# A change to a kernel

A Trainium2 kernel in raw Bass. Each change is traced through the code before it is run; then its result is given, and at the end why.

## The inputs

From the reference program:

~~~python
D_MODEL = 1024
BATCH = 1
SEQ = 1024
DEPTH = 1
CHUNK = 64
Q_BLOCK = 128
EPS = 1e-6
MIX_WIDTH = D_MODEL
SB_HEAD_DIM = 64
SB_HEADS = (MIX_WIDTH // 2) // SB_HEAD_DIM
SB_WIDTH = SB_HEADS * SB_HEAD_DIM
MLA_V = 64
MLA_HEADS = (MIX_WIDTH - SB_WIDTH) // MLA_V
MLA_WIDTH = MLA_HEADS * MLA_V
MLA_NOPE = 64
MLA_ROPE = 32
MLA_Q_RANK = 384
MLA_KV_RANK = 256
ROPE_THETA = 10000.0
IN_SPLITS = (SB_WIDTH, SB_WIDTH, SB_WIDTH, MLA_Q_RANK, MLA_KV_RANK, MLA_ROPE)
IN_WIDTH = sum(IN_SPLITS)
MEM_TOKENS = 256
MEM_HEADS = 4
MEM_HEAD_DIM = D_MODEL // MEM_HEADS
N_GROUPS = 4
EXPERTS_PER_GROUP = 4
N_EXPERTS = N_GROUPS * EXPERTS_PER_GROUP
EXPERT_TOP_K = 2
EXPERT_FF = 512
kernel_name = "hybrid_stickbreak_mla_mem_hmoe_layer"
~~~

The reference program's inputs, by name, type and shape:

~~~text
x: float32 [1, 1024, 1024]
mem: float32 [1, 256, 1024]
positions: int32 [1, 1024]
norm_mix_g: float32 [1024]
w_in: float32 [1024, 2208]
mla_q_norm_g: float32 [384]
w_uq: float32 [384, 768]
mla_kv_norm_g: float32 [256]
w_ukv: float32 [256, 1024]
mla_qn_g: float32 [64]
mla_qr_g: float32 [32]
mla_kn_g: float32 [64]
mla_kr_g: float32 [32]
sb_out_g: float32 [512]
mla_out_g: float32 [512]
w_o: float32 [1024, 1024]
norm_mem_g: float32 [1024]
mem_src_g: float32 [1024]
w_mq: float32 [1024, 1024]
w_mkv: float32 [1024, 2048]
mem_qhead_g: float32 [256]
mem_khead_g: float32 [256]
w_mo: float32 [1024, 1024]
norm_moe_g: float32 [1024]
w_group: float32 [1024, 4]
b_group: float32 [4]
w_router: float32 [1024, 16]
b_router: float32 [16]
w_gate: float32 [16, 1024, 512]
w_up: float32 [16, 1024, 512]
w_down: float32 [16, 512, 1024]
~~~

## The kernel

This version passes the check below. Parts that the changes do not touch are left out, as marked.

~~~python
import math
import numpy as np
import concourse.bass as bass
from concourse import mybir
from contextlib import ExitStack
F32 = mybir.dt.float32
F32R = mybir.dt.float32r
BF16 = mybir.dt.bfloat16
I32 = mybir.dt.int32
ACT = mybir.ActivationFunctionType
ALU = mybir.AluOpType
AX = mybir.AxisListType
P = 128
SEQ, DM, MEM = 1024, 1024, 256
T, DC, MT = SEQ // P, DM // P, MEM // P
EPS = 1e-6
HEADS, HD = 8, 64
PAIRS = HEADS // 2
NOPE, ROPE = 64, 32
QK = NOPE + ROPE
HALF = ROPE // 2
QR, KVR = 384, 256
SBW = HEADS * HD
MLA0 = 3 * SBW
MLAW = QR + KVR + ROPE
# ... lines 26 to 30 left out
GRP = 4
UNITS = {"sb": [(p, g) for g in (1, 0) for p in range(PAIRS)], "mla": [(p, g) for g in (0, 1) for p in range(PAIRS)]}
N_UNITS = 2 * PAIRS
ROWS = 2 * GRP
# ... lines 35 to 38 left out
class Steps:
    def __init__(self, eng, own):
        self.eng, self.own, self.counts, self.last = eng, own, {}, None
    def __call__(self, ins, sem=None):
        sem = self.own if sem is None else sem
# ... lines 44 to 46 left out
    def settle(self):
        self.eng.wait_ge(*self.last)
def blocks(kind, u):
    return GRP * (UNITS[kind][u][1] + 1)
GROUPS = (("w_v", 2 * SBW, SBW), ("w_q", 0, SBW), ("w_k", SBW, SBW), ("w_cq", MLA0, QR), ("w_ckv", MLA0 + QR, KVR + ROPE),
# ... lines 52 to 60 left out
def row(kind, n):
    u, k = divmod(n, ROWS)
# ... lines 63 to 76 left out
def late_heads(u, j):
    return ("kf", "qf")[j] if u == PAIRS - 1 and j in (0, 1) else None
# ... lines 79 to 82 left out
def transposition_rounds():
    rounds = []
    def add(kind, key, engine, n=2):
# ... lines 86 to 104 left out
    for i in range(T - 1):
        add("kf", i, "act")
        add("qf", i, "act")
# ... lines 108 to 135 left out
def moe_layer(nc, x, mem, positions, norm_mix_g, w_in, mla_q_norm_g, w_uq, mla_kv_norm_g, w_ukv,
# ... lines 137 to 144 left out
    for _, engine in ROUNDS:
# ... lines 146 to 153 left out
    with ctx:
        def sem(name):
            return ctx.enter_context(nc.semaphore(name))
# ... lines 157 to 217 left out
        mqT_h = cut(16384, HEADS, SEQ)
        mkT_h = cut(24576, HEADS, SEQ)
        v_mla = cut(32768, T, SBW)
        w_q = cut(12288, 3, HEADS * QK)
        w_kv = ((cut(14592, 512), cut(15104, 512)), (cut(15616, 512), junk[:, 0:512]))
        sq_q = cut(36864, 2, HEADS, QK)
        sq_k = cut(38400, 2, HEADS, NOPE)
        qfs = (cut(41216, HEADS, QK), cut(41984, HEADS, QK), cut(39424, HEADS, QK))
        kfs = (cut(42752, HEADS, QK), cut(43520, HEADS, QK), cut(40192, HEADS, QK))
# ... lines 227 to 284 left out
        before = small("before", [P, P])
        ones = small("ones", [P, P])
        cos = small("cos", [P, T, HALF])
        sin = small("sin", [P, T, HALF])
        rtmp = small("rtmp", [P, 5, P])
        mix_sum = rtmp[:, 0:2, :]
        lane = rtmp[:, 2, :]
        slot_no = rtmp[:, 3, 0:TAB]
        pos_i = small("pos_i", [P, T], I32)
        posf = small("posf", [P, T])
        invf = small("invf", [P, HALF])
# ... lines 296 to 298 left out
        gq96 = small("gq96", [P, QK])
        gk96 = small("gk96", [P, QK])
# ... lines 301 to 304 left out
        kr_all = rtmp[:, 3:5, :].rearrange("p a (b c) -> p (a b) c", c=ROPE)
# ... lines 306 to 308 left out
        mst = small("mst", [P, 32])
        rst = small("rst", [P, 32])
        nwt = small("nwt", [P, 32])
# ... lines 312 to 328 left out
        m2_last = mst[:, 2 * T:2 * T + 2]
# ... lines 330 to 333 left out
        strips = rtmp[:, 0, :]
        choose = rtmp[:, 1, 0:NG + NE]
# ... lines 336 to 344 left out
        posk = small("posk", [P, 2, T], I32)
        adr = small("adr", [P, 2, 2 * T], I32)
# ... lines 347 to 350 left out
        nums = small("nums", [P, 2 * NE], I32)
        eidt = small("eidt", [P, SLOTS], I32)
        newt = small("newt", [P, SLOTS], I32)
        ends_i = small("ends_i", [P, NE], I32)
        idx_all = over("idx_all", I32, 9216, TAB, 2)
        idx = small("idx", [P, 2], I32)
# ... lines 357 to 365 left out
        s_gcol = sem("mem_gain_loaded")
        s_ang = sem("angles_ready")
        s_rot = sem("rotary_tables_ready")
        s_const = sem("constants_made")
        s_xin = [sem(f"input_tile_loaded{i}") for i in range(XIN)]
        s_mem = [sem(f"mem_tile_loaded{i}") for i in range(MT)]
        s_w0 = [sem(f"w_v_part_loaded{i}") for i in range(4)]
        s_wld = [[sem(f"weight_group_loaded{b}{i}") for i in range(2)] for b in range(2)]
        s_wh = sem("weight_group_high_ready")
        s_wl = sem("weight_group_rest_ready")
        s_sq = sem("mean_square_ready")
        s_rr = sem("rstd_ready")
        s_xn = sem("input_tile_normed")
        s_t = sem("transposition_bank_full")
        s_te = {"act": sem("transposition_bank_emptied_by_act"), "dve": sem("transposition_bank_emptied_by_dve")}
        s_hh = sem("normed_input_high_ready")
        s_mkn = sem("mem_k_normed")
        s_spill = sem("mem_k_spilled")
        s_vspill = sem("mem_v_times_w_mo_spilled")
        s_wmo = [sem(f"w_mo_loaded{h}") for h in range(MH)]
        s_mk1 = sem("mem_k_reloaded")
        s_vw = sem("value_rows_written")
        s_va = sem("values_moved_by_a_row")
        s_vd = sem("value_differences_ready")
        s_pr = sem("projection_product")
        s_pc = {"act": sem("projection_copied_by_act"), "dve": sem("projection_copied_by_dve")}
        s_s = sem("sb_scores_full")
        s_f = sem("sb_fail_ready")
        s_fm = sem("sb_fail_masked")
        s_w = sem("sb_weights_ready")
        s_pv = sem("sb_value_product")
        s_o = sem("sb_output_copied")
        s_wuq = sem("w_uq_loaded")
        s_cr = sem("mla_down_rstd")
        s_red = sem("mla_squares_summed")
# ... lines 401 to 406 stand in the diff
        s_pn = sem("mla_probabilities_ready")
        s_mpv = sem("mla_value_product")
        s_mo = sem("mla_output_copied")
        s_wo = sem("w_o_loaded")
        s_wmq = [sem(f"w_mq_loaded{c}") for c in range(DC)]
        s_woh = sem("w_o_high_ready")
        s_wol = sem("w_o_rest_ready")
        s_wqh = sem("w_mq_high_ready")
        s_wql = sem("w_mq_rest_ready")
        s_mvo = [sem(f"mvo_reloaded{i}") for i in range(4)]
        s_mvh = sem("mvo_high_ready")
        s_mvl = sem("mvo_rest_ready")
        s_moeg = sem("moe_gain_loaded")
        s_x = [sem(f"x_tile_loaded{i}") for i in range(2)]
        s_mxh = sem("mix_high_ready")
        s_mxl = sem("mix_rest_ready")
        s_mxq = sem("mix_squared")
        s_msq = sem("mixed_squares")
        s_om = sem("mix_product")
        s_h1 = sem("half_of_mix_added")
        s_h1q = sem("h1_mean_square")
        s_hth1 = sem("h1T_high_ready")
        s_mph = sem("mem_probs_high_ready")
        s_msc = sem("mem_scores_full")
        s_mnb = sem("mem_maximum_ready")
        s_me = sem("mem_exp_ready")
        s_mp = sem("mem_probabilities_ready")
        s_mqf = sem("mem_query_first_half")
        s_cho = sem("choice_of_strips_made")
        s_mq = sem("mem_query_product")
        s_mqo = sem("mem_query_copied")
        s_mqs = sem("mem_query_scale_ready")
        s_mop = sem("mem_output_product")
        s_h2 = sem("h2_ready")
        s_h2q = sem("h2_mean_square")
# ... lines 442 to 502 left out
        def scores_of(kind, n):
            if kind == "mla" and n < ROWS * PAIRS:
# ... lines 505 to 507 left out
        def _(sp):
# ... lines 509 to 535 left out
            with nc.allow_non_contiguous_dma(reason="small gain vectors laid along the partitions"):
                for dst, src in ((gmh[:, 0:2], mem_qhead_g.rearrange("(c p) -> p c", p=P)),
# ... lines 538 to 540 left out
                                 (gk96[0:NOPE, 0:1], mla_kn_g.rearrange("(p c) -> p c", c=1)),
                                 (gq96[:, NOPE:QK], mla_qr_g.partition_broadcast(P)),
                                 (gk96[0:NOPE, 1:2], mla_qn_g.rearrange("(p c) -> p c", c=1)),
                                 (gk96[:, NOPE:QK], mla_kr_g.partition_broadcast(P)),
# ... lines 545 to 582 left out
            sp.dma_start(w_q, chunks(w_uq, 0, HEADS * QK)).then_inc(s_wuq, 16)
# ... lines 584 to 588 left out
            for h in range(HEADS):
                sp.wait_ge(s_ms, ROWS * (PAIRS + h // 2 + 1))
# ... lines 591 to 637 left out
            sp.wait_ge(s_ya, all_added)
            sp.sem_inc(s_end, 1)
            sp.wait_ge(s_ys, FIRST_ROWS)
        @block.gpsimd
        def _(pool):
            do = Steps(pool, s_pool)
            INV = (np.float32(THETA) ** (-(np.arange(HALF, dtype=np.float32) * np.float32(2.0) / np.float32(ROPE)))).astype(np.float32)
            do(pool.memset(ident[:, :], 0.0))
            do(pool.memset(ones[:, :], 1.0))
            for j in range(HALF):
                do(pool.memset(invf[:, j:j + 1], float(INV[j])))
            do.settle()
            do(pool.affine_select(out=ident[:, :], in_=ident[:, :], compare_op=ALU.not_equal, fill=1.0,
                                  base=0, pattern=[[-1, P]], channel_multiplier=1))
            do(pool.affine_select(out=before[:, :], in_=ones[:, :], compare_op=ALU.is_gt, fill=0.0,
                                  base=0, pattern=[[1, P]], channel_multiplier=-1))
            do(pool.iota(nums[:, 0:NE], pattern=[[1, NE]], base=0, channel_multiplier=0))
            do(pool.iota(nums[:, NE:NE + T - 1], pattern=[[P, T - 1]], base=P, channel_multiplier=0))
            do(pool.iota(nums[:, NE + T:NE + 2 * T], pattern=[[P, T]], base=0, channel_multiplier=1))
            do(pool.iota(eidt[:, :], pattern=[[1, SLOTS]], base=0, channel_multiplier=0))
            do.settle()
            do(pool.tensor_copy(tie4[:, :], nums[:, 0:EG]))
            do(pool.tensor_copy(thr[:, :], nums[:, NE:NE + T - 1]))
            do(pool.tensor_copy(tokf[:, :], nums[:, NE + T:NE + 2 * T]))
            do(pool.tensor_copy(slotf[:, :], eidt[:, :]))
            do.settle()
            do(pool.tensor_scalar(tok1[:, :], tokf[:, :], 1.0, None, ALU.add))
            do(pool.tensor_scalar(tie4[:, :], tie4[:, :], -1.0, float(EG), ALU.mult, ALU.add))
            do(pool.tensor_scalar(pad_row[:, :], tokf[:, 0:1], float(SEQ + 1), None, ALU.add))
            do(pool.memset(v_ahead[0:1, 0, :], 0.0))
            do(pool.memset(tiny[:, :], 0.0), s_const)
            for n in range(ROWS * N_UNITS):
                u, r, a = row("sb", n)
                t = GRP * UNITS["sb"][u][1] + r
                block_ = f_sb[:, n % FAILS, t * P:(t + 1) * P]
# ... lines 673 to 678 stand in the diff
            do.settle()
            do(pool.tensor_copy(lane, whole), s_lane)
            do(pool.tensor_copy(slot_no, whole[:, 0:TAB]), s_lane)
            pool.wait_ge(s_idx, 1)
            pool.wait_ge(s_tnd, 16 * T)
            pool.wait_ge(s_ys, FIRST_ROWS)
            def pick(column, n):
                pool.tensor_copy(idx[:, 0:n], idx_all[:, column, 0:n].rearrange("p a b -> p (a b)")).then_inc(s_ic, 1)
            def fetch(token):
                pool.indirect_dma_start(out=xg, out_offset=None, in_=tn_dram,
                                        in_offset=bass.IndirectOffsetOnAxis(ap=token, axis=0)).then_inc(s_xg, 16)
            def add_rows():
                pool.indirect_dma_start(out=out2, out_offset=bass.IndirectOffsetOnAxis(ap=idx[:, 1:2], axis=0),
                                        in_=ysb, in_offset=None, bounds_check=SEQ - 1, oob_is_err=False,
                                        compute_op=ALU.add).then_inc(s_ya, 16)
            fetch(idx_all[:, 0, 0:1])
            pool.wait_ge(s_xt, 2)
            fetch(idx_all[:, 1, 0:1])
            pool.wait_ge(s_plan, 1)
            n_slots = pool.value_load(ends_i[0:1, NE - 1:NE], min_val=NE, max_val=SLOTS - 1)
            pool.sem_inc(s_yf, 1)
            with pool.Fori(0, n_slots) as s:
                column = pool.snap(s + 2)
                pool.wait_ge(s_xt, 2 * s + 4)
                pick(bass.ds(column, 1), 2)
                pool.wait_ge(s_ic, s + 1)
                pool.sem_inc(s_go, 1)
                fetch(idx[:, 0:1])
                pool.wait_ge(s_yo, 2 * s + 2)
                pool.sem_inc(s_go, 1)
                add_rows()
                pool.wait_ge(s_ya, 16 * s + 16)
                pool.sem_inc(s_yf, 1)
            all_fetched = pool.snap(16 * n_slots + 32)
            all_split = pool.snap(2 * n_slots + 2)
# ... lines 714 to 717 left out
        def _(act):
# ... lines 719 to 726 left out
            def squares(n):
# ... lines 728 to 733 left out
                do.settle()
# ... lines 735 to 757 left out
            def mean_square(src, n, to):
                do(act.activation(junk_b[:, 0:n], src, ACT.Square, scale=n ** -0.5, accum_out=mst[:, to:to + 1]))
                do.settle()
            def down_taken(g, i):
# ... lines 762 to 765 left out
                else:
                    mean_square(src[:, 0:KVR], KVR, T + i)
                    mean_square(src[:, KVR:KVR + ROPE], ROPE, 2 * T + i)
                    do(act.activation(cn_kv[:, i % 2, :], src[:, 0:KVR], ACT.Copy))
                    do(act.activation(kr_all[:, i, :], src[:, KVR:KVR + ROPE], ACT.Copy), s_pc["act"])
# ... lines 771 to 859 left out
            for dst, src in ((sin, rtmp[:, 0, :]), (cos, rtmp[:, 1, :])):
# ... lines 861 to 882 left out
            def spread(kind, bufs, u, j, a, s_done):
                i = ROUND[kind, u, j, a]
                k = round_number(kind, u, j, a)
                lo = P * max(0, j - GRP * UNITS[kind][u][1])
                if k >= 4:
                    act.wait_ge(s_done, k - 3)
                empty((kind, u, j, a), bufs[:, k % 4, lo:512], bank(i % 2)[:, lo:512])
# ... lines 890 to 892 left out
            def attention(kind, bufs, s_done, one):
                for n in range(ROWS):
# ... lines 895 to 898 left out
                    if kind == "mla" and n in (1, 3):
                        up_turned("kf" if n == 1 else "qf", T - 2)
# ... lines 901 to 903 left out
                for u in range(N_UNITS):
# ... lines 905 to 911 left out
                    for j in range(-1, blocks(kind, u)):
                        if j >= 0:
                            for a in range(2):
                                spread(kind, bufs, u, j, a, s_done)
                        if kind == "mla" and j >= 0 and late_heads(u, j):
                            up_turned(late_heads(u, j), T - 1)
                        for k in steps.get(j, ()) if more else ():
                            one(ROWS * (u + 1) + k)
# ... lines 920 to 927 left out
            def up_turned(kind, i):
                for half in range(2):
                    j = ROUND[(kind, i, half)]
                    act.wait_ge(s_t, j + 1)
                    do(act.activation((mkT_h if kind == "kf" else mqT_h)[0:QK, 4 * half:4 * half + 4, i * P:(i + 1) * P],
                                      bank(j % 2)[0:QK, :].rearrange("p (a b) -> p a b", a=4), ACT.Copy,
                                      scale=gk96[0:QK, 0:1] if kind == "kf" else 1.0), s_te["act"])
            for i in range(T):
                if i < T:
                    rq, rkv = crst[:, i:i + 1], crst[:, T + i:T + i + 1]
                    qf, kf = qfs[i % 3], kfs[i % 3]
                    act.wait_ge(s_p3, 2 * i + 1)
                    if i >= 2:
                        act.wait_ge(s_red, i - 1)
                    if i >= 3:
                        act.wait_ge(s_t, ROUND[("kf", i - 3, 1)] + 1)
                    for half in range(2):
                        hs = slice(4 * half, 4 * half + 4)
                        kv = bank(6 + half).rearrange("p (a b) -> p a b", a=4)
                        do(act.activation(sq_k[:, i % 2, hs, :], kv[:, :, 0:NOPE], ACT.Square, scale=rkv))
                        do(act.activation(kf[:, hs, 0:NOPE], kv[:, :, 0:NOPE], ACT.Copy, scale=rkv))
                        do(act.activation(v_mla[:, i, 4 * half * HD:(4 * half + 4) * HD].rearrange("p (a b) -> p a b", a=4),
                                          kv[:, :, NOPE:NOPE + HD], ACT.Copy, scale=rkv), s_q3 if half else None)
                if i >= 2:
                    up_turned("kf", i - 2)
                if i < T:
                    act.wait_ge(s_p3, 2 * i + 2)
                    if i >= 3:
                        act.wait_ge(s_t, ROUND[("qf", i - 3, 1)] + 1)
                    for half in range(2):
                        hs = slice(4 * half, 4 * half + 4)
                        src = bank(4 + half)[:, 0:4 * QK].rearrange("p (a b) -> p a b", a=4)
                        do(act.activation(sq_q[:, i % 2, hs, :], src, ACT.Square, scale=rq))
                        do(act.activation(qf[:, hs, :], src, ACT.Copy, scale=rq), s_q3 if half else None)
                if i >= 2:
                    up_turned("qf", i - 2)
            def exps(n):
# ... lines 965 to 972 left out
                do(act.activation(p_row(u, r, a)[:, 0:L], scores_of("mla", n)[:, 0:L], ACT.Exp, scale=QK ** -0.5,
# ... lines 974 to 982 left out
            def wide(key2, dst, sem_=None):
                for half in range(2):
                    i = ROUND[(*key2, half)]
                    act.wait_ge(s_t, i + 1)
                    do(act.activation(dst[:, 4 * half:4 * half + 4, :].rearrange("p a b -> p (a b)"), bank(i % 2), ACT.Copy),
                       sem_ if sem_ is not None else s_te["act"])
            def mean_square_of(j, to, sem_):
                do(act.activation(junk_b[:, 0:DM].rearrange("p (a b) -> p a b", a=DC), mixT[:, :, tile_of(j)],
                                  ACT.Square, scale=DM ** -0.5, accum_out=to), sem_)
                do.settle()
# ... lines 993 to 1002 left out
            for j in range(T):
# ... lines 1004 to 1010 left out
                if j >= 2:
                    act.wait_ge(s_h1, 2 * (j - 1))
                    mean_square_of(j - 2, mst[:, j - 2:j - 1], s_h1q)
# ... lines 1014 to 1016 left out
            for j in (T - 2, T - 1):
                act.wait_ge(s_h1, 2 * (j + 1))
                mean_square_of(j, mst[:, j:j + 1], s_h1q)
            def query_squares(j, half):
                act.wait_ge((s_mqf, s_mq)[half], j + 1)
                for h in (2 * half, 2 * half + 1):
                    do(act.activation(junk_b[:, 0:MHD], pair(1)[:, MHD * h:MHD * (h + 1)], ACT.Square,
                                      scale=MHD ** -0.5, accum_out=m4[:, h:h + 1]))
                    do.settle()
# ... lines 1026 to 1080 left out
            def last_squares(half):
# ... lines 1082 to 1085 left out
                do.settle()
# ... lines 1087 to 1126 left out
        def _(dve):
            do = Steps(dve, s_dve)
            def one(ins, sem_=None):
                do(ins, sem_)
                do.settle()
            def rsqrt(y, v, sem_=None):
                n = v.shape[-1]
                w = nwt[:, 0:n]
                one(dve.tensor_scalar(w.bitcast(I32), v.bitcast(I32), 1, None, ALU.logical_shift_right))
                one(dve.tensor_scalar(y.bitcast(I32), w.bitcast(I32), -1.0, float(0x5F3759DF), ALU.mult, ALU.add))
# ... lines 1137 to 1147 left out
                one(dve.tensor_tensor(y, y, w, ALU.mult), sem_)
            def rotate(v, cos_, sin_):
                n = v.shape[1]
                a, b = v[:, :, 0:HALF], v[:, :, HALF:ROPE]
                t0, t1, t2 = (rtmp[:, i, 0:n * HALF].rearrange("p (a b) -> p a b", a=n) for i in range(3))
# ... lines 1153 to 1155 left out
                do(dve.tensor_tensor(a, t0, t1, ALU.subtract))
                one(dve.tensor_tensor(b, b, cos_, ALU.mult))
                one(dve.tensor_tensor(b, b, t2, ALU.add))
            def rstds(pair_):
                dve.wait_ge(s_sq, 2 * pair_ + 2)
                c = slice(2 * pair_, 2 * pair_ + 2)
                one(dve.tensor_scalar(ms[:, c], ms[:, c], EPS, None, ALU.add))
                rsqrt(rr[:, c], ms[:, c], s_rr)
            def input_rest(key, split_):
                for half in range(2):
# ... lines 1166 to 1168 left out
                    do(dve.tensor_tensor(split_[1][v], bank(i % 2).rearrange("p (a b) -> p a b", a=4),
                                         split_[0][v].bitcast(F32), ALU.subtract), s_te["dve"])
            def weight_rest(g, ks=range(DC)):
                gain = gx if g < IN_GROUPS else gmem
                for k in ks:
                    dve.wait_ge(s_wh, DC * g + k + 1)
                    do(dve.scalar_tensor_tensor(out=w_split[g][1][:, k, :], in0=w_raw[g][:, k, :], scalar=gain[:, k:k + 1],
                                                in1=w_split[g][0][:, k, :].bitcast(F32), op0=ALU.mult, op1=ALU.subtract), s_wl)
# ... lines 1177 to 1184 left out
            def angles():
# ... lines 1186 to 1188 left out
                ang, cyc, tmp = rtmp[:, 0, :], rtmp[:, 1, :], rtmp[:, 2, :]
                a3 = ang.rearrange("p (a b) -> p a b", a=T)
                one(dve.tensor_tensor(a3, posf[:, :].unsqueeze(2).to_broadcast([P, T, HALF]),
                                      invf[:, :].unsqueeze(1).to_broadcast([P, T, HALF]), ALU.mult))
                one(dve.tensor_scalar(tmp, ang, 1.0 / (2 * math.pi), None, ALU.mult))
                one(dve.tensor_copy(cyc.bitcast(I32), tmp))
                one(dve.tensor_copy(tmp, cyc.bitcast(I32)))
# ... lines 1196 to 1198 left out
                PI = float(np.nextafter(np.float32(math.pi), np.float32(0)))
                def wrap(v, w, sem_=None):
# ... lines 1201 to 1204 left out
                    one(dve.tensor_scalar(v, v, PI, -PI, ALU.min, ALU.max), sem_)
# ... lines 1206 to 1235 left out
            for i in range(T):
# ... lines 1237 to 1239 left out
                do(dve.tensor_tensor(v_sb[:, i, :], v_ahead[:, i, :], v_sb[:, i, :], ALU.subtract), s_vd)
# ... lines 1241 to 1251 left out
            do(dve.memset(gk96[NOPE:QK, 0:1], 1.0))
            do(dve.tensor_tensor(gk96[0:NOPE, 0:1], gk96[0:NOPE, 0:1], gk96[0:NOPE, 1:2], ALU.mult))
            one(dve.tensor_tensor(gmh[:, 0:2], gmh[:, 0:2], gmh[:, 2:4], ALU.mult))
            dve.wait_ge(*copied(FIRST_OF[IN_GROUPS + 2] - 1))
            one(dve.tensor_scalar(mst[:, :], mst[:, :], EPS, None, ALU.add))
            rsqrt(rst[:, :], mst[:, :])
            for j in range(MT):
                c = slice(3 * T + MH * j, 3 * T + MH * j + MH)
                kv = k_raw[:, j, :].rearrange("p (a b) -> p a b", a=MH)
                do(dve.tensor_tensor(kv, kv, rst[:, c].unsqueeze(2).to_broadcast([P, MH, MHD]), ALU.mult), s_mkn)
            one(dve.tensor_copy(crst[:, :], rst[:, 0:3 * T]), s_cr)
# ... lines 1263 to 1267 left out
                    do(dve.tensor_copy(mvT[:, 4 * (g - 7) + i, :], product_bank(m)[:, 0:MEM]), s_pc["dve"])
            mem_values_taken(7)
            dve.wait_ge(s_rot, 2)
            one(dve.tensor_tensor(kr_all, kr_all, crst[:, 2 * T:3 * T].unsqueeze(2).to_broadcast([P, T, ROPE]), ALU.mult))
            one(dve.tensor_tensor(kr_all, kr_all, gk96[:, NOPE:QK].unsqueeze(1).to_broadcast([P, T, ROPE]), ALU.mult))
            rotate(kr_all, cos[:, :, :], sin[:, :, :])
            one(dve.tensor_copy(posf[:, :], pos_i[:, :]), s_cr)
            mem_values_taken(8)
            def out_rows(kind, u, s_prod, s_copied, chunk0):
                p, g = UNITS[kind][u]
                dve.wait_ge(s_prod, prod_count(kind, u))
                dst, src = mixT[:, chunk0 + p, 512 * g:512 * (g + 1)], bank(6 + u % 2)
                if kind == "sb":
                    last = v_lastT[:, p, GRP * g:GRP * g + GRP].unsqueeze(2).to_broadcast([P, GRP, P])
                    do(dve.tensor_tensor(dst.rearrange("p (a b) -> p a b", a=GRP), src.rearrange("p (a b) -> p a b", a=GRP),
                                         last, ALU.add), s_copied)
                else:
                    do(dve.tensor_copy(dst, src), s_copied)
            dve.wait_ge(s_te["act"], EMPTIED[ROUND["last_values", 0, 0]][1])
            for n in range(ROWS * N_UNITS):
                u, r, a = row("sb", n)
                L = P * (GRP * UNITS["sb"][u][1] + r + 1)
                dve.wait_ge(s_fm, n + 1)
                before_ = u - 1 if last_row("sb", r) else u - 2
                if n == ROWS:
                    dve.wait_ge(s_pr, len(PRODUCTS))
                if before_ >= 0:
                    dve.wait_ge(s_t, LAST["sb", before_] + 1)
                do(dve.tensor_tensor_scan(w_row(u, r, a)[:, 0:L][:, ::-1], f_sb[:, n % FAILS, 0:L][:, ::-1],
                                          tiny.to_broadcast([P, L]), 1.0, ALU.mult, ALU.add), s_w)
                if u >= 2 and n % ROWS == 1:
                    if u == 2:
                        dve.wait_ge(s_vspill, 16 * DC)
                    out_rows("sb", u - 2, s_pv, s_o, 0)
            for u in range(N_UNITS - 2, N_UNITS):
# ... lines 1303 to 1313 stand in the diff
                rsqrt(rst[:, 8:32], mst[:, 8:32])
            def heads_made(t):
                qf, kf = qfs[t % 3], kfs[t % 3]
                def spread(c, n):
                    return rst[:, c:c + HEADS].unsqueeze(2).to_broadcast([P, HEADS, n])
                rope = qf[:, :, NOPE:QK]
                do(dve.tensor_tensor(qf[:, :, 0:NOPE], qf[:, :, 0:NOPE], spread(8, NOPE), ALU.mult))
                do(dve.tensor_tensor(kf[:, :, 0:NOPE], kf[:, :, 0:NOPE], spread(24, NOPE), ALU.mult))
                one(dve.tensor_tensor(rope, rope, spread(16, ROPE), ALU.mult))
                one(dve.tensor_tensor(rope, rope, gq96[:, NOPE:QK].unsqueeze(1).to_broadcast([P, HEADS, ROPE]), ALU.mult))
                rotate(rope, cos[:, t, :].unsqueeze(1).to_broadcast([P, HEADS, HALF]),
                       sin[:, t, :].unsqueeze(1).to_broadcast([P, HEADS, HALF]))
                do(dve.tensor_copy(kf[:, :, NOPE:QK], kr_all[:, t, :].unsqueeze(1).to_broadcast([P, HEADS, ROPE])), s_qkf)
            for t in range(T - 1):
                head_roots(t)
                heads_made(t)
            def maximum(n):
                u, r, a = row("mla", n)
                L = P * (GRP * UNITS["mla"][u][1] + r + 1)
                src = scores_of("mla", n)
                dve.wait_ge(s_ms, n + 1)
                one(dve.memset(src[0:64, L - 64:L], -1e30))
                one(dve.tensor_reduce(mx[:, n % 4:n % 4 + 1], src[:, 0:L], AX.X, ALU.max))
                do(dve.tensor_scalar(nb[:, n % 4:n % 4 + 1], mx[:, n % 4:n % 4 + 1], -(QK ** -0.5), None, ALU.mult), s_nb)
            def scale_rows(n):
                u, r, a = row("mla", n)
                L = P * (GRP * UNITS["mla"][u][1] + r + 1)
                dve.wait_ge(s_e, n + 1)
                one(dve.reciprocal(ri[:, n % 4:n % 4 + 1], rs[:, n % 4:n % 4 + 1]))
                probs = p_row(u, r, a)[:, 0:L]
                do(dve.tensor_scalar(probs, probs, ri[:, n % 4:n % 4 + 1], None, ALU.mult), s_pn)
            def w_o_rest(u):
                for c in range(2 * (u - PAIRS), 2 * (u - PAIRS) + 2):
                    dve.wait_ge(s_woh, c + 1)
                    do(dve.scalar_tensor_tensor(out=wo_split[1][:, c, :], in0=wo_raw[:, c, :], scalar=gmix[:, c:c + 1],
                                                in1=wo_split[0][:, c, :].bitcast(F32), op0=ALU.mult, op1=ALU.subtract), s_wol)
            def maxima(n):
                L = P * (row("mla", n)[1] + 1)
                src = psum[:, 2 + n % 4:4 + n % 4, :]
                both = slice(n % 4, n % 4 + 2)
                dve.wait_ge(s_ms, n + 2)
                one(dve.memset(src[0:64, :, L - 64:L], -1e30))
                one(dve.tensor_reduce(mx[:, both], src[:, :, 0:L], AX.X, ALU.max))
                dve.tensor_scalar(nb[:, both], mx[:, both], -(QK ** -0.5), None, ALU.mult).then_inc(s_nb, 2)
            def scale_both(n):
                both = slice(n % 4, n % 4 + 2)
                dve.wait_ge(s_e, n + 2)
                one(dve.reciprocal(ri[:, both], rs[:, both]))
                for k in (n, n + 1):
                    u, r, a = row("mla", k)
                    probs = p_row(u, r, a)[:, 0:P * (r + 1)]
# ... lines 1365 to 1378 stand in the diff
                maximum(n)
                if n % ROWS >= 1:
                    scale_rows(n - 1)
                if n % ROWS == ROWS - 1:
                    scale_rows(n)
                if n % ROWS == 1:
                    out_rows("mla", n // ROWS - 2, s_mpv, s_mo, 4)
                if n >= ROWS * (PAIRS + 2) and n % ROWS == 3:
                    w_o_rest(n // ROWS - 2)
            def rest(s, part, steps):
                n = (DC if part < 2 else FC) // PARTS
                for c in steps:
                    k = slice(n * c, n * c + n)
                    dve.wait_ge(s_hi[part], PARTS * s + c + 1)
                    ins = dve.tensor_tensor(split[part][1][:, k, :], stage[part][:, k, :],
                                            split[part][0][:, k, :].bitcast(F32), ALU.subtract)
                    if c % 2:
                        ins.then_inc(s_lo[part], 1)
            def tile_of(j):
                return slice(ORDER[j] * P, (ORDER[j] + 1) * P)
            def turned_rest(key, dst, ready, n):
                for half in range(2):
                    i = ROUND[(*key, half)]
                    dve.wait_ge(ready, 2 * n + half + 1)
                    v = slice(4 * half, 4 * half + 4)
                    do(dve.tensor_tensor(dst[1][:, v, :], bank(i % 2).rearrange("p (a b) -> p a b", a=4),
                                         dst[0][:, v, :].bitcast(F32), ALU.subtract), s_te["dve"])
            def mix_rest(j):
                dve.wait_ge(s_mxh, j + 1)
                do(dve.tensor_tensor(mix_of(1, j), mixT[:, :, tile_of(j)], mix_of(0, j).bitcast(F32), ALU.subtract), s_mxl)
            def mixed_squares(j):
                dve.wait_ge(s_mxq, j + 1)
                do(dve.tensor_reduce(mix_sum, mix_sqs[min(j, 1)].rearrange("p (g c) t -> p g t c", g=2), AX.X, ALU.add), s_msq)
            def part_bank(n):
                return out_pair(n).rearrange("p (a b) -> p a b", a=DC)
# ... lines 1414 to 1420 left out
            for j in range(T):
# ... lines 1422 to 1425 left out
                one(dve.tensor_scalar(st2[:, :], bank(i_ % 2)[:, 0:2], 1.0 / SBW, EPS, ALU.mult, ALU.add), s_te["dve"])
# ... lines 1427 to 1441 left out
                do(dve.scalar_tensor_tensor(out=wmq_split[1][:, j, :], in0=wmq_raw[:, j, :], scalar=ghq[:, j:j + 1],
                                            in1=wmq_split[0][:, j, :].bitcast(F32), op0=ALU.mult, op1=ALU.subtract), s_wql)
            r1, r1sq = rst[:, 0:T], rst[:, T:2 * T]
            def query_scale(j):
                dve.wait_ge(s_mqo, 2 * j + 2)
                one(dve.tensor_scalar(v4[:, :], m4[:, :], r1sq[:, j:j + 1], EPS, ALU.mult, ALU.add))
# ... lines 1448 to 1453 left out
            def moe_input(j):
                dve.wait_ge(s_h2q, j + 1)
                one(dve.tensor_scalar(m2[:, :], m2[:, :], EPS, None, ALU.add))
# ... lines 1457 to 1470 left out
            one(dve.tensor_scalar(r1sq, mst[:, 0:T], EPS, None, ALU.add))
            rsqrt(r1, r1sq)
            one(dve.tensor_tensor(r1sq, r1, r1, ALU.mult))
            def mvo_rest(cs):
                for c in cs:
                    dve.wait_ge(s_mvh, c + 1)
                    do(dve.tensor_tensor(mvo_split[1][:, c, :], mvo_raw[:, c, :], mvo_split[0][:, c, :].bitcast(F32),
                                         ALU.subtract), s_mvl)
# ... lines 1479 to 1482 left out
            do(dve.tensor_tensor(wr[:, :, :], wr[:, :, :], gmoe[:, :].unsqueeze(2).to_broadcast([P, DC, NG + NE]), ALU.mult),
# ... lines 1484 to 1488 left out
            def softmax_maximum(j):
                dve.wait_ge(s_msc, j + 1)
                one(dve.tensor_reduce(mmx[:, :], pair(2).rearrange("p (a b) -> p a b", a=MH), AX.X, ALU.max))
                one(dve.tensor_tensor(mmx[:, :], mmx[:, :], sc[:, :], ALU.mult))
                do(dve.tensor_scalar(mnb[:, :], mmx[:, :], -1.0, None, ALU.mult), s_mnb)
            def probabilities(j, v):
                dve.wait_ge(s_me, MH * (j + 1))
                one(dve.reciprocal(mri[:, :], mrs[:, :]))
                do(dve.tensor_tensor(v, v, mri[:, :].unsqueeze(2).to_broadcast([P, MH, MEM]), ALU.mult), s_mp)
# ... lines 1498 to 1515 left out
            do(dve.tensor_copy(marks[:, T, :], tiny[:, 0:1].to_broadcast([P, NE])))
# ... lines 1517 to 1540 left out
            one(dve.tensor_scalar(m2[:, :], m2_last[:, 0:1], m2_last[:, 1:2], EPS, ALU.add, ALU.add))
            rsqrt(rt2[:, :], m2[:, :], s_rt)
            logits(T - 1)
            do.settle()
            gl = lg[:, :, 0:NG]
            def over(v, n):
                return v.unsqueeze(2).to_broadcast([P, T, n])
            def along(v, n=T):
                return v.unsqueeze(1).to_broadcast([P, n, v.shape[-1]])
            gmax, low, top1, top2 = (rsm[:, c, :] for c in range(4))
            def first_of(best, values, mark_):
                one(dve.tensor_tensor(eq, values, over(best, EG), ALU.is_equal))
                one(dve.tensor_tensor(eq, eq, along(tie4[:, :]), ALU.mult))
                one(dve.tensor_reduce(low, eq, AX.X, ALU.max))
                one(dve.tensor_tensor(mark_, eq, over(low, EG), ALU.is_equal))
            def outer(dst, group, expert):
                return dve.tensor_tensor(dst.rearrange("p t (g e) -> p t g e", g=NG), group.unsqueeze(3).to_broadcast([P, T, NG, EG]),
                                         expert.unsqueeze(2).to_broadcast([P, T, NG, EG]), ALU.mult)
            one(dve.tensor_reduce(gmax, gl, AX.X, ALU.max))
            first_of(gmax, gl, og)
            one(dve.tensor_tensor(by_group.rearrange("p (t e) g -> p t e g", t=T),
                                  lg[:, :, NG:NG + NE].rearrange("p t (g e) -> p t e g", g=NG),
                                  og.unsqueeze(2).to_broadcast([P, T, EG, NG]), ALU.mult))
            one(dve.tensor_reduce(sel.rearrange("p t e -> p (t e)"), by_group, AX.X, ALU.add))
            one(dve.tensor_reduce(top1, sel, AX.X, ALU.max))
            first_of(top1, sel, o1)
            one(dve.scalar_tensor_tensor(out=sel2, in0=o1, scalar=-3e38, in1=sel, op0=ALU.mult, op1=ALU.add))
            one(dve.tensor_reduce(top2, sel2, AX.X, ALU.max))
# ... lines 1569 to 1571 left out
            do(dve.tensor_tensor(s4[:, 1, :, :], gl, over(gmax, NG), ALU.subtract))
            one(dve.tensor_tensor(rsm[:, 7, :], top2, top1, ALU.subtract), s_lgd)
# ... lines 1574 to 1579 left out
            one(dve.tensor_tensor(above, total.unsqueeze(2).to_broadcast([P, NE, T - 1]), along(thr[:, :], NE), ALU.is_gt))
            one(dve.tensor_reduce(extra, above, AX.X, ALU.add))
            one(dve.tensor_tensor_scan(ends, ones[:, 0:NE], extra, 0.0, ALU.add, ALU.add))
            one(dve.scalar_tensor_tensor(out=place, in0=along(ends_0[:, 0:NE]), scalar=float(P), in1=ranks,
                                         op0=ALU.mult, op1=ALU.add), s_te["dve"])
            one(dve.tensor_tensor(picked.rearrange("p (c t) e -> p c t e", c=2), mark.rearrange("p (c t) e -> p c t e", c=2),
                                  place.unsqueeze(1).to_broadcast([P, 2, T, NE]), ALU.mult))
            flat = posk[:, :, :].rearrange("p c t -> p (c t)")
            one(dve.tensor_reduce(rsm[:, 13:15, :].rearrange("p c t -> p (c t)"), picked, AX.X, ALU.add))
            one(dve.tensor_copy(flat, rsm[:, 13:15, :].rearrange("p c t -> p (c t)")))
            do(dve.tensor_scalar(adr[:, 0, :], flat, P - 1, None, ALU.bitwise_and))
            one(dve.tensor_scalar(adr[:, 1, :], flat, 7, None, ALU.logical_shift_right))
# ... lines 1592 to 1595 left out
            for c in range(2):
                v = slice(c * T, c * T + T)
                one(dve.tensor_tensor(hit[:, v, :], slot_no.unsqueeze(1).to_broadcast([P, T, TAB]),
                                      adrf[:, 1, v].unsqueeze(2).to_broadcast([P, T, TAB]), ALU.is_equal))
                do(dve.tensor_tensor(token_at[:, v, :], hit[:, v, :], tok1[:, :].unsqueeze(2).to_broadcast([P, T, TAB]), ALU.mult))
                for v in (slice(c * T, c * T + T // 2), slice(c * T + T // 2, c * T + T)):
                    do(dve.tensor_tensor(onehot[:, v, :], lane.unsqueeze(1).to_broadcast([P, T // 2, P]),
                                         adrf[:, 0, v].unsqueeze(2).to_broadcast([P, T // 2, P]), ALU.is_equal), s_ab)
            dve.wait_ge(s_ex, 2)
            one(dve.tensor_reduce(rsm[:, 9, :], s4[:, 2, :, :], AX.X, ALU.add))
# ... lines 1606 to 1614 left out
            one(dve.tensor_tensor(share_rest, shares, share_high.bitcast(F32), ALU.subtract))
            do(dve.tensor_tensor(share_at[:, :, 0, :], hit,
                                 share_high.bitcast(F32).unsqueeze(2).to_broadcast([P, 2 * T, TAB]), ALU.mult))
            one(dve.tensor_tensor(share_at[:, :, 1, :], hit,
                                  share_rest.unsqueeze(2).to_broadcast([P, 2 * T, TAB]), ALU.mult), s_sh)
# ... lines 1620 to 1623 left out
            one(dve.tensor_tensor(slot_cmp, slotf[:, :].unsqueeze(2).to_broadcast([P, SLOTS, NE]), along(ends, SLOTS), ALU.is_ge))
            one(dve.tensor_reduce(junk[:, 512:512 + SLOTS], slot_cmp, AX.X, ALU.add))
            one(dve.tensor_scalar(junk[:, 512:512 + SLOTS], junk[:, 512:512 + SLOTS], float(NE - 1), None, ALU.min))
# ... lines 1627 to 1629 left out
            def rows_rest(s):
                for half in range(2):
                    v = slice(4 * half, 4 * half + 4)
                    dve.wait_ge(s_xh, 2 * s + 1 + half)
                    dve.tensor_tensor(xT[1][:, v, :], bank(half).rearrange("p (a b) -> p a b", a=4),
                                      xT[0][:, v, :].bitcast(F32), ALU.subtract).then_inc(s_xl, 1)
# ... lines 1636 to 1642 left out
            with dve.Fori(0, n_slots) as s:
# ... lines 1644 to 1651 left out
                for half in range(2):
                    v = slice(2 * half, 2 * half + 2)
                    dve.wait_ge(s_hth, 2 * s + 1 + half)
                    dve.tensor_tensor(hTe[1][:, v, :], bank(5 - 2 * half)[:, 0:2 * P].rearrange("p (a b) -> p a b", a=2),
                                      hTe[0][:, v, :].bitcast(F32), ALU.subtract).then_inc(s_htl, 1)
# ... lines 1657 to 1662 left out
        def _(pe):
# ... lines 1664 to 1677 left out
            def product(dst, pairs_, sem_=None):
# ... lines 1679 to 1681 left out
                if sem_ is not None:
                    mm.then_inc(sem_, 1)
            def halves(pair_, lhs, rhs, sem_, n=DC):
                for half in range(2):
                    product(bank(2 * pair_ + half), [(lhs(k), rhs(k, half)) for k in range(n)],
                            sem_ if half else None)
            def split_product(dst, n, lhs, rhs, sem_=None, ks=None, ready=None):
# ... lines 1689 to 1693 left out
                if sem_ is not None:
                    mm.then_inc(sem_, 1)
# ... lines 1696 to 1786 left out
            def attention(kind, rows, bufs, s_full, s_free, s_ready, s_prod, s_copied, scores, value, between):
# ... lines 1788 to 1798 left out
                def score(u, ks):
                    p, g = UNITS[kind][u]
                    rows_ = [(ROWS * u + k, *row(kind, ROWS * u + k)[1:]) for k in ks]
                    L = P * (GRP * g + rows_[0][1] + 1)
                    last, deep = rows_[-1][0], 2
                    if kind == "mla" and last <= ROWS * PAIRS:
                        deep = 3 if last == ROWS * PAIRS else 4
                    if last >= deep:
                        pe.wait_ge(s_free, last + 1 - deep)
                    if kind == "mla" and last == ROWS * PAIRS + ROWS - 2:
                        pe.wait_ge(s_te["act"], EMPTIED[ROUND["qf", T - 1, 1]][1])
# ... lines 1810 to 1820 left out
                for k in range(0, ROWS, 2):
# ... lines 1822 to 1824 left out
                for u in range(N_UNITS):
# ... lines 1826 to 1828 left out
                    pe.wait_ge(s_ready, ROWS * (u + 1))
                    for j in range(nj):
# ... lines 1831 to 1838 left out
                        if kind == "mla" and late_heads(u, j):
                            pe.wait_ge(s_qkf, T)
# ... lines 1841 to 1864 left out
            pe.wait_ge(s_f, 8 * HEADS)
            pe.wait_ge(s_wuq, 80)
            def turn_up(kind, i):
                src = (qfs if kind == "qf" else kfs)[i % 3]
                for half in range(2):
                    turn((kind, i, half), [src[:, 4 * half + c, :] for c in range(4)])
            for i in range(T):
                at = slice(i * P, (i + 1) * P)
                if i >= 1:
                    pe.wait_ge(s_q3, 2 * i - 1)
# ... lines 1875 to 1877 left out
                if i >= 2:
                    pe.wait_ge(s_qkf, i - 1)
                    turn_up("kf", i - 2)
                if i >= 1:
                    pe.wait_ge(s_q3, 2 * i)
                for half in range(2):
                    product(bank(4 + half)[:, 0:4 * QK],
                            [(cT[:, k, at], w_q[:, k, 4 * QK * half:4 * QK * (half + 1)]) for k in range(3)],
                            s_p3 if half else None)
                if i >= 2:
                    turn_up("qf", i - 2)
            def last_tile_but_one(i):
                if i == 0:
                    pe.wait_ge(s_qkf, T - 1)
                    turn_up("kf", T - 2)
                    pe.wait_ge(s_q3, 2 * T)
                if i == 1:
                    turn_up("qf", T - 2)
            pe.wait_ge(s_te["act"], EMPTIED[ROUND[("qf", GRP - 1, 1)]][1])
            attention("mla", p_row, pT_sb, s_ms, s_e, s_pn, s_mpv, s_mo,
                      lambda p, a, t: (mqT_h[0:QK, 2 * p + a, t * P:(t + 1) * P], lambda b, e: mkT_h[0:QK, 2 * p + a, b:e]),
                      lambda p, a, j: v_mla[:, j, P * p + HD * a:P * p + HD * a + HD], last_tile_but_one)
            def split_half(dst, n, lhs, w, cols, ks, sem_=None, ready=None):
# ... lines 1901 to 1906 left out
                if sem_ is not None:
                    mm.then_inc(sem_, 1)
# ... lines 1909 to 1913 left out
            pe.wait_ge(s_e, 8 * HEADS)
# ... lines 1915 to 1936 left out
            def whole(pair_, lhs, w, sem_, kind, j, ready=None, last=range(4, DC), first_sem=None):
# ... lines 1938 to 1942 left out
                if last:
                    split_half(bank(2 * pair_ + 1), DC, lhs, w, second, last, sem_)
# ... lines 1945 to 2031 left out
            for t in range(T):
                mm = pe.matmul(dst[:, (t + 1) * NE:(T + 1) * NE].rearrange("p (t e) -> p t e", e=NE), ones_r,
                               marks[:, t, :].unsqueeze(1).to_broadcast([P, T - t, NE]), start=False, stop=(t == T - 1))
# ... lines 2035 to 2111 left out
~~~

## The check

Each version is built for the chip and then run in the instruction-level simulator with its race detector on. The run must end, and the outputs must be finite and agree with the reference within bounds. A version can fail by a data race, a semaphore race, a deadlock, NaN or inf, wrong values, a read of memory that it has not written, or a refusal by the build. The simulator fills memory that was never written with NaN and refuses most reads of bytes that still belong to an earlier tile. The race detector takes semaphore waits and drains, with what follows from them, as order. Queue order serves between TensorE's matmuls and transposes, except in the row-tile case below; on another engine it does not order a compute instruction's write after an earlier compute instruction's read, whatever the distance. It also counts as data races, when nothing orders them, two engines on one PSUM bank and 32-partition quadrant, reads included; two matmuls from different row tiles of one tiling mode into one bank and quadrant; and two Pool instructions in which different Q7 cores both read or both write the same 16 partitions, the cores being counted from each operand's start partition. A wait on an engine's compute instruction covers its earlier compute instructions. Most reads of SBUF or PSUM bytes last written under another tensor's name are refused, padding included.

## Change 1, to the kernel above

~~~diff
--- before.py
+++ after.py
@@ -401,6 +401,7 @@
         s_p3 = sem("mla_up_product")
         s_q3 = sem("mla_up_copied")
         s_qkf = sem("mla_heads_ready")
+        s_hsum = sem("last_tile_squares_summed")
         s_ms = sem("mla_scores_full")
         s_nb = sem("mla_maximum_ready")
         s_e = sem("mla_exp_ready")
@@ -673,6 +674,51 @@
                 pool.wait_ge(s_f, n + 1)
                 pool.affine_select(out=block_, in_=block_, compare_op=ALU.is_gt, fill=1.0, base=0,
                                    pattern=[[-1, P]], channel_multiplier=1).then_inc(s_fm, 1)
+            def last_heads():
+                t = T - 1
+                qf, kf, sq = qfs[t % 3], kfs[t % 3], t % 2
+                rope = qf[:, :, NOPE:QK]
+                a, b = rope[:, :, 0:HALF], rope[:, :, HALF:ROPE]
+                ab, ba, keep = (rtmp[:, i, :].rearrange("p (h c) -> p h c", h=HEADS) for i in range(3))
+                def spread(c, n):
+                    return rst[:, c:c + HEADS].unsqueeze(2).to_broadcast([P, HEADS, n])
+                def of_tile(v):
+                    return v[:, t, :].unsqueeze(1).to_broadcast([P, HEADS, HALF])
+                pool.wait_ge(s_q3, 2 * T)
+                do(pool.tensor_copy(kf[:, :, NOPE:QK], kr_all[:, t, :].unsqueeze(1).to_broadcast([P, HEADS, ROPE])))
+                pool.wait_ge(s_hsum, 1)
+                for c, n in ((8, NOPE), (16, ROPE), (24, NOPE)):
+                    do(pool.tensor_scalar(mst[:, c:c + 8], mst[:, c:c + 8], 1.0 / n, EPS, ALU.mult, ALU.add))
+                do.settle()
+                v, y, w = mst[:, 8:32], rst[:, 8:32], nwt[:, 8:32]
+                do(pool.tensor_scalar(w.bitcast(I32), v.bitcast(I32), 1, None, ALU.logical_shift_right))
+                do.settle()
+                do(pool.tensor_scalar(y.bitcast(I32), w.bitcast(I32), -1.0, float(0x5F3759DF), ALU.mult, ALU.add))
+                do.settle()
+                for k in range(3):
+                    do(pool.tensor_tensor(w, y, y, ALU.mult))
+                    do.settle()
+                    do(pool.tensor_tensor(w, w, v, ALU.mult))
+                    do.settle()
+                    do(pool.tensor_scalar(w, w, -0.5, 1.5, ALU.mult, ALU.add))
+                    do.settle()
+                    do(pool.tensor_tensor(y, y, w, ALU.mult))
+                    do.settle()
+                do(pool.tensor_tensor(rope, rope, spread(16, ROPE), ALU.mult))
+                do(pool.tensor_tensor(kf[:, :, 0:NOPE], kf[:, :, 0:NOPE], spread(24, NOPE), ALU.mult))
+                do(pool.tensor_tensor(qf[:, :, 0:NOPE], qf[:, :, 0:NOPE], spread(8, NOPE), ALU.mult))
+                do.settle()
+                do(pool.tensor_tensor(rope, rope, gq96[:, NOPE:QK].unsqueeze(1).to_broadcast([P, HEADS, ROPE]), ALU.mult))
+                do.settle()
+                do(pool.tensor_tensor(ab, a, of_tile(sin), ALU.mult))
+                do(pool.tensor_tensor(ba, b, of_tile(sin), ALU.mult))
+                do(pool.tensor_tensor(keep, a, of_tile(cos), ALU.mult))
+                do.settle()
+                do(pool.tensor_tensor(a, keep, ba, ALU.subtract))
+                do(pool.tensor_tensor(keep, b, of_tile(cos), ALU.mult))
+                do.settle()
+                do(pool.tensor_tensor(b, keep, ab, ALU.add), s_qkf)
+            last_heads()
             pool.wait_ge(s_qkf, T)
             whole = rtmp[:, 4, :].bitcast(I32)
             do(pool.iota(whole, pattern=[[1, P]], base=0, channel_multiplier=0))
@@ -1303,11 +1349,13 @@
                 out_rows("sb", u, s_pv, s_o, 0)
             do.settle()
             do(dve.memset(mixT[:, 0:PAIRS, 0:1], 0.0))
-            def head_roots(t):
+            def head_sums(t, sem_):
                 dve.wait_ge(s_q3, 2 * t + 2)
                 do(dve.tensor_reduce(mst[:, 8:16], sq_q[:, t % 2, :, 0:NOPE], AX.X, ALU.add))
                 do(dve.tensor_reduce(mst[:, 16:24], sq_q[:, t % 2, :, NOPE:QK], AX.X, ALU.add))
-                one(dve.tensor_reduce(mst[:, 24:32], sq_k[:, t % 2, :, :], AX.X, ALU.add), s_red)
+                one(dve.tensor_reduce(mst[:, 24:32], sq_k[:, t % 2, :, :], AX.X, ALU.add), sem_)
+            def head_roots(t):
+                head_sums(t, s_red)
                 do(dve.tensor_scalar(mst[:, 8:16], mst[:, 8:16], 1.0 / NOPE, EPS, ALU.mult, ALU.add))
                 do(dve.tensor_scalar(mst[:, 16:24], mst[:, 16:24], 1.0 / ROPE, EPS, ALU.mult, ALU.add))
                 one(dve.tensor_scalar(mst[:, 24:32], mst[:, 24:32], 1.0 / NOPE, EPS, ALU.mult, ALU.add))
@@ -1365,14 +1413,12 @@
                     do(dve.tensor_scalar(probs, probs, ri[:, k % 4:k % 4 + 1], None, ALU.mult), s_pn)
             for n in range(0, ROWS * PAIRS, 2):
                 maxima(n)
+                if n == 0:
+                    head_sums(T - 1, s_hsum)
                 if n % ROWS >= 2:
                     scale_both(n - 2)
                 if n % ROWS == ROWS - 2:
                     scale_both(n)
-                    if n // ROWS == 0:
-                        head_roots(T - 1)
-                    if n // ROWS == 1:
-                        heads_made(T - 1)
                 if n >= 2 * ROWS and n % ROWS == 0:
                     out_rows("mla", n // ROWS - 2, s_mpv, s_mo, 4)
             for n in range(ROWS * PAIRS, ROWS * N_UNITS):
~~~

### Trace

1. The diff in order.
 - Hunk 1: a new semaphore `s_hsum`.
 - Hunk 2: Pool gains `last_heads()` for tile T-1 = 7. It touches `qfs[1]`, `kfs[1]`, `kr_all`, `mst[:, 8:32]`, `rst[:, 8:32]`, `nwt[:, 8:32]`, `rtmp` rows 0 to 2, `cos`, `sin`, `gq96`, `s_q3`, `s_hsum` and `s_qkf`.
 - Hunk 3: DVE's `head_roots` is split. `head_sums(t, sem_)` does three reductions into `mst`, and the scaling and roots stay in `head_roots`.
 - Hunk 4: in the `maxima` loop DVE runs `head_sums(T - 1, s_hsum)` at n = 0. `head_roots(T - 1)` at n = 6 and `heads_made(T - 1)` at n = 14 are gone.

2. Counts of `s_qkf`. DVE's loop `for t in range(T - 1)` gives 7 increments, and Pool's last instruction gives the eighth. Can Pool's increment stand in for one of DVE's at PE's `pe.wait_ge(s_qkf, i - 1)` or at the wait for T-1 = 7? Pool waits for `s_hsum` 1 first. DVE raises that after `heads_made(6)`, and a wait on an engine's compute instruction covers its earlier compute instructions. So the value is 7 before Pool can add. PE's wait for T and Pool's own `pool.wait_ge(s_qkf, T)` reach exactly 8.

3. Counts of `s_red` and `s_hsum`. `s_red` now gets 7 increments instead of 8. The printed wait is `act.wait_ge(s_red, i - 1)`, at most 6 for i = 7, so it is met. `s_hsum` gets one increment and one wait for 1.

4. Can the earlier `head_sums(7)` deadlock? It follows `maxima(0)`, which waits for `s_ms` 2, then it waits for `s_q3` 16. ACT posts the sixteenth in its tile loop after `s_p3` 16, `s_red` 6 and the transpositions of tile 4, before its attention code. PE makes `s_p3` 16 in its own loop before attention. PE's `last_tile_but_one(0)` asks `s_qkf` for 7, already given. Pool's sequence needs only `s_q3` 16 and `s_hsum` 1. PE asks `s_qkf` for 8 only at `late_heads`, u = 3. No cycle appears in the printed lines.

5. First Pool write: `kf[:, :, NOPE:QK]` in `kfs[1]`, from `kr_all[:, 7, :]`. Could PE still be reading tile 4 from that buffer? At i = 7 ACT waits for `s_t` of `("kf", 4, 1)` before posting `s_q3` for that tile, and Pool waits for `s_q3` 16. Is `kr_all` finished? DVE rotates it before the tile loop, and ACT's `s_red` wait for 6 at i = 7 follows that rotation. Both orders reach Pool through `s_q3`.

6. Shared statistics. DVE's `heads_made(6)` reads `rst`, and `rsqrt` used `nwt`. Pool touches all three small arrays only after `s_hsum` 1, which covers those uses. `mst[:, 8:32]` is written by the three reductions that `s_hsum` closes. Later DVE uses of `nwt` and `rst` are in the mix phase or after it, behind PE's wait for `s_qkf` 8 through its products.

7. Operand legality on Pool. Every operand is in SBUF, starts at partition 0 and is 4 bytes wide, so no PSUM access and no crossed Q7 cores arise. One doubtful item is `pool.tensor_scalar(w.bitcast(I32), v.bitcast(I32), 1, None, ALU.logical_shift_right)`. The Trainium skill does not say whether Pool takes a 32-bit shift, so that stays a small build risk. The seed and three Newton steps match what a reciprocal root needs: w = y·y, w·v, 1.5 - 0.5w, y·w, each settled.

8. Scaling of the heads. Three products on `rope`, `kf` NOPE and `qf` NOPE write disjoint columns, then a settle. The `gq96` product is in place on `rope`, then a settle. Each reads bytes finished before it.

9. Rotation, by instruction, with `ab`, `ba`, `keep` = `rtmp` rows 0, 1, 2:
 - `ab` = a·sin, `ba` = b·sin, `keep` = a·cos, then `do.settle()`;
 - `do(pool.tensor_tensor(a, keep, ba, ALU.subtract))` reads row 2;
 - `do(pool.tensor_tensor(keep, b, of_tile(cos), ALU.mult))` writes row 2;
 - `do.settle()`, then b = `keep` + `ab` with `s_qkf`.
 The arithmetic is right: a·cos - b·sin and b·cos + a·sin. The question is the second pair: what orders the write of row 2 after the subtraction's read of it? There is no `do.settle()` between them. `Steps` has a separate `settle` that performs the wait, and every dependent pair in this function calls it explicitly, so `do` is not shown to wait itself; lines 44 to 46 are left out. The check states that queue order on an engine other than TensorE does not order a write after an earlier read.

10. Is the overlap real in bytes? `keep` is `rtmp[:, 2, :]`, 128 columns seen as 8 × 16. The read and the write cover all 128 columns on all 128 partitions. Each Q7 core serves the same 16 partitions in both, which rules out a crossing of cores but supplies no wait. The Trainium skill's GPSIMD page says that consecutive Pool instructions are held back only by a semaphore wait. DVE's `rotate` differs here: after `a = t0 - t1` it writes `b`, whose earlier readers are not the subtraction just issued, and then uses a third scratch `t2`.

11. Remaining places. The write of `a` follows a settle that covers the reads of `a` in `ab` and `keep`. The final write of `b` follows the settle covering b·cos. `whole = rtmp[:, 4, :]` overwrites part of `kr_all` only after `pool.wait_ge(s_qkf, T)`, which covers Pool's own copy and DVE's. `lane` overwrites row 2 after the same wait. `sq_q` and `sq_k` of tile 7 are now read earlier than before, so later reuse of them is no tighter. PE reads `qfs[1]` and `kfs[1]` at u = 3, after `s_qkf` 8.

12. Weighing. Counts, cross-engine orders and formulas hold on the printed lines. The unsettled overwrite of `keep` stands on every schedule, since no wait separates the read from the write. Values would probably come out right, but the detector should report a write after an unordered read. A build refusal of the Pool shift is the lesser alternative. The forecast is a data race in `last_heads()` on `rtmp` row 2.

Verdict before the run: it fails with a data race (chance of passing: 6 in 100).

### Result

The version was refused by the build.

~~~text
AssertionError: tensor_scalar on nc.gpsimd: op0=logical_shift_right and op1=bypass must each be one of bypass, add, subtract, mult, max, min, is_equal, is_gt, is_ge, is_le, is_lt, the Pool engine's TENSOR_SCALAR op set (neuron-cc: NCC_IXCG966 "Instruction engine check failed (Pool)"; a bit-vector op pair is a Vector-engine-only form there, NCC_IBIR766). not_equal and the bit-vector ops run on nc.vector.tensor_scalar; divide, pow, mod and abs_max on neither engine's tensor_scalar
  line 2155, in kernel: moe_layer(nc, *args, out)
  line 642, in moe_layer: @block.gpsimd
  line 721, in _: last_heads()
  line 694, in last_heads: do(pool.tensor_scalar(w.bitcast(I32), v.bitcast(I32), 1, None, ALU.logical_shift_right))
~~~

## Trying a fix

The build refuses line 694, reached from `last_heads()` at line 721: `logical_shift_right` is outside Pool's `tensor_scalar` op set. Step 7 quoted this line but left it as a small risk. The shift only halves the bits of `v` for the seed 0x5F3759DF - bits/2. A repair on Pool can form that seed with allowed ops: convert the bits to fp32 in `w`, then multiply by -0.5 and add the constant, with int32 output. No other printed Pool line uses a bit op. The fault of steps 9 and 10 lies behind the refusal: `keep` is overwritten with no wait after the subtraction reads it. `ba` is read there too, and row 3 belongs to `kr_all`, so a settle is the cure.

~~~diff
--- before.py
+++ after.py
@@ -692,7 +692,7 @@
                 do.settle()
                 v, y, w = mst[:, 8:32], rst[:, 8:32], nwt[:, 8:32]
-                do(pool.tensor_scalar(w.bitcast(I32), v.bitcast(I32), 1, None, ALU.logical_shift_right))
+                do(pool.tensor_copy(w, v.bitcast(I32)))
                 do.settle()
-                do(pool.tensor_scalar(y.bitcast(I32), w.bitcast(I32), -1.0, float(0x5F3759DF), ALU.mult, ALU.add))
+                do(pool.tensor_scalar(y.bitcast(I32), w, -0.5, float(0x5F3759DF), ALU.mult, ALU.add))
                 do.settle()
                 for k in range(3):
@@ -716,4 +716,5 @@
                 do.settle()
                 do(pool.tensor_tensor(a, keep, ba, ALU.subtract))
+                do.settle()
                 do(pool.tensor_tensor(keep, b, of_tile(cos), ALU.mult))
                 do.settle()
~~~

Pool now gets only a converting copy, `mult` and `add`. Rounding the bits to fp32 moves the seed by tens of units in about 10^9, which three Newton steps absorb. The added settle orders the write of `keep` after its read and changes no count of `s_qkf`. The remaining risks are Pool's fp32-to-int32 output and an alias in a left-out line; both weigh less than the closed faults. Chance of passing: 83 in 100.

The patched version passed the check.

The run confirms that the build accepts the copy and the `mult`/`add` seed, and that values and orders pass; nothing was run on a chip. The patch cures the refusal and keeps the root on Pool. The settle was never tested alone; it gives up the overlap of the subtraction with b·cos. "so a settle is the cure" is too strong: `b` could be multiplied in place, as its read into `ba` is already settled.

## Why change 1 failed

The rule comes from the message: bit-vector ops belong to the Vector engine's `tensor_scalar`. Before the change these lines were protected by their engine, since DVE's `rsqrt` issues the same shift as `dve.tensor_scalar(...)`. The builder asserts while it traces the Pool block, before simulation.

On a chip. The build refuses this version, so no program exists and nothing reaches a chip.

The trace in hindsight. Step 7 went wrong: it quoted the very instruction that was refused and left it as "a small build risk". Step 12 then ranked it below a race that needs a built program, although a refusal by the build is met before any simulated fault. The printed code gave a hint: the shift appeared only as `dve.tensor_scalar`, while the printed Pool `tensor_scalar` calls before the change use only `ALU.add` and `ALU.mult`. The rule itself had to be known.

The unsettled rewrite of `keep` in step 9 follows from the check's rule, but the refused version was never simulated. The patched version has a settle there, so its pass does not show whether the detector would have reported the race. Step 10 overstates the GPSIMD page of the Trainium skill: a Q7 core starts the next instruction only after it finishes its own share of the one before, and the page asks for a wait where a different core wrote the partitions that are read.

To carry over. When arithmetic moves from VectorE to Pool, check the ALU op of every moved instruction against Pool's op set for that instruction: a logical shift in `tensor_scalar` is refused. Settle a doubtful operand or op before weighing a race, since a refusal by the build is met before any simulated fault.
